# A change to a kernel

A Trainium2 kernel in Tile for eight cores. Each change is traced through the code before it is run; then its result is given, and at the end why.

## The inputs

From the reference program:

~~~python
D_MODEL = 1024
BATCH = 1
SEQ = 512
DEPTH = 1
N_META = 16
FOURIER_GROUPS = 4
FOURIER_GROUP_DIM = 128
FOURIER_WIDTH = FOURIER_GROUPS * FOURIER_GROUP_DIM
CONV_HEADS = 8
CONV_HEAD_DIM = 64
CONV_WIDTH = CONV_HEADS * CONV_HEAD_DIM
CONV_TAPS = 3
N_BRANCHES = 2
D_FF = 2816
RMS_EPS = 1e-6
IN_COLS = FOURIER_WIDTH + 3 * CONV_WIDTH + N_BRANCHES * D_MODEL
DILATED_PATTERNS = ((128, 1), (512, 4), (2048, 16))
N_GROUPS = len(DILATED_PATTERNS)
HEADS_PER_GROUP = 4
N_HEADS_A = N_GROUPS * HEADS_PER_GROUP
HEAD_DIM = 128
QKV_WIDTH = N_HEADS_A * HEAD_DIM
ATTN_OUT = HEADS_PER_GROUP * HEAD_DIM
CONV_DIM = D_MODEL
CONV_WIDTH_2 = 31
FFN_CONV_WIDTH = 3
N_BUCKETS = 32
MAX_DISTANCE = 2048
IN_WIDTH = 3 * QKV_WIDTH + 2 * CONV_DIM + 2 * D_MODEL
LN_EPS = 1e-5
NEG_INF = -1e30
_drawn_inputs = setup_float32
def setup_float32(seed=0):
    out = dict(first_inputs(seed))
    for name, value in second_inputs(seed + 1).items():
        if name != "x":
            out[name + "_2"] = value
    return out
def setup_float32(seed=0):
    import zlib
    import numpy as np
    out = dict(_drawn_inputs(seed))
    spreads = {}
    factors = {'b_gates': 8.0,
     'conv_b_mix': 7.19,
     'g_mix_post': 3.018,
     'g_ffn_pre': 2.872,
     'conv_b_ffn': 5.981,
     'g_ffn_post': 14.79,
     'b_gate_2': 38.48,
     'conv_ln_b_2': 55.926,
     'ffn_conv_b_2': 23.197,
     'rel_bias_2': 3.258,
     'conv_dw_b_2': 31.187,
     'conv_ln_g_2': 23.206,
     'norm_mix_pre_2': 4.672,
     'norm_mix_post_2': 17.342,
     'norm_ffn_pre_2': 4.257,
     'norm_ffn_post_2': 19.8}
    for name, (base, spread) in spreads.items():
        noise = np.random.default_rng([zlib.crc32(name.encode()), seed]).standard_normal(out[name].shape)
        drawn = base * np.exp(spread * noise) if base else spread * noise
        out[name] = __import__('jax').numpy.asarray(drawn.astype(out[name].dtype))
    for name, factor in factors.items():
        out[name] = (out[name] * factor).astype(out[name].dtype)
    return out
def setup_inputs():
    return {k: jnp.asarray(v).astype(jnp.bfloat16) for k, v in setup_float32(0).items()}
~~~

## The kernel

This version passes the check below.

~~~python
import numpy as np
import ml_dtypes
import concourse.bass as bass
from concourse import mybir
BF = mybir.dt.bfloat16
F32 = mybir.dt.float32
ALU = mybir.AluOpType
ACTF = mybir.ActivationFunctionType
AX = mybir.AxisListType
ET = mybir.EngineType
D = 1024
L1 = 528
NEG = -1e30
GROUP = [list(range(8))]
def input_shard_spec():
    return {
        "w_down": (None, ("core_a", "core_b", "hbm"), None),
        "w_down_2": (None, ("core_a", "core_b", "hbm"), None),
    }
def _bf(a):
    return np.ascontiguousarray(np.asarray(a, np.float32)).astype(ml_dtypes.bfloat16)
def _dft_tables():
    c = np.arange(128)
    ang = 2 * np.pi * ((c[:, None] * c[None, :]) % 128) / 128
    feat = np.concatenate([np.cos(ang), np.sin(ang)], 1) / np.sqrt(128.0)
    t = np.arange(L1)
    seq = np.zeros((2, L1, 2, 264))
    for hf in range(2):
        tp = (15 + 64 * np.arange(8)[:, None] + 33 * hf + np.arange(33)[None, :]).reshape(-1)
        a = 2 * np.pi * ((t[:, None] * tp[None, :]) % L1) / L1
        seq[hf, :, 0] = np.cos(a) / np.sqrt(L1)
        seq[hf, :, 1] = -np.sin(a) / np.sqrt(L1)
    return _bf(feat), _bf(seq.reshape(2 * L1, 528))
def _bucket(dist):
    d = np.maximum(dist, 1).astype(np.float32)
    large = 16 + (np.log(d / np.float32(16)) / np.float32(np.log(2048 / 16)) * np.float32(16)).astype(np.int32)
    large = np.minimum(large, 31)
    return np.where(dist < 16, dist, large)
def _bias_tables():
    dist = 543 - np.arange(800)
    valid = dist >= 0
    b = _bucket(np.maximum(dist, 0))
    onehot = np.zeros((32, 800))
    onehot[b[valid], np.arange(800)[valid]] = 1.0
    mask = np.full((3, 800), NEG)
    mask[0][valid & (dist <= 128)] = 0.0
    mask[1][valid & (dist % 4 == 0)] = 0.0
    mask[2][valid & (dist % 16 == 0)] = 0.0
    return _bf(onehot), _bf(mask)
def kernel(tc, ins, outs):
    nc = tc.nc
    out = outs[0]
    pid = nc.partition_id()
    hf = pid % 2
    g4 = pid // 2
    feat_np, seq_np = _dft_tables()
    onehot_np, mask_np = _bias_tables()
    feat_d = nc.inline_tensor(feat_np, name="feat_tab")
    seq_d = nc.inline_tensor(seq_np, name="seq_tab")
    onehot_d = nc.inline_tensor(onehot_np, name="onehot_tab")
    bmask_d = nc.inline_tensor(mask_np, name="bmask_tab")
    ident_d = nc.inline_tensor(_bf(np.concatenate([np.eye(128), np.eye(128)[::-1]], 1)), name="ident_tab")
    bvec_d = nc.dram_tensor("bvec_scratch", [3, 768], BF)
    sb = tc.sbuf_pool(name="sb", bufs=1)
    psp = tc.psum_pool(name="ps", bufs=8)
    with sb as P, psp as PS:
        def T(shape, dt, name, tag=None):
            return P.tile(shape, dt, name=name, tag=tag or name)
        def bank(dt=F32):
            return PS.tile([128, 512 if dt == F32 else 1024], dt, name="bank", tag="bank")
        mm = nc.tensor.matmul
        V = nc.vector
        A = nc.scalar
        G = nc.gpsimd
        def bc(ap, shape):
            return ap.to_broadcast(shape)
        idf = T([128, 256], BF, "ident")
        ident = idf[:, 0:128]
        flip = idf[:, 128:256]
        ones = T([128, 128], BF, "ones")
        eps6 = T([128, 1], F32, "eps6")
        eps5 = T([128, 1], F32, "eps5")
        V.memset(ones[:], 1.0)
        V.memset(eps6[:], 1e-6)
        V.memset(eps5[:], 1e-5)
        xt = T([128, 5, D], BF, "xt", "xt")
        x2 = ins["x"][0]
        for i in range(4):
            (nc.sync if i % 2 == 0 else nc.scalar).dma_start(out=xt[:, i, :], in_=x2[128 * i:128 * i + 128, :])
        nc.sync.dma_start(out=xt[0:16, 4, :], in_=ins["meta_tokens"][:, :])
        nc.scalar.dma_start(out=idf[:], in_=ident_d[:, :])
        v0 = T([14, 128], BF, "v0")
        def vrow(dst, row, src, n):
            G.dma_start(out=dst[row:row + n, :], in_=src)
        def r8(name):
            return ins[name][0].rearrange("(k p) -> k p", p=128)
        vrow(v0, 0, r8("g_mix_pre"), 8)
        def wcols(t, src, off, n):
            nc.sync.dma_start(
                out=t, in_=src[:, bass.ds(off, n)].rearrange("(k p) n -> p k n", p=128)
            )
        w1 = ins["w_in"][0]
        w1s = {}
        w1t = T([128, 6, 8, 128], BF, "w1t", "w1t")
        for nm, off in (("u", g4 * 128), ("c", g4 * 128 + 512), ("v", g4 * 128 + 1536), ("b", g4 * 128 + 1024),
                        ("g0", pid * 128 + 2048), ("g1", pid * 128 + 3072)):
            w1s[nm] = w1t[:, len(w1s)]
            wcols(w1s[nm], w1, off, 128)
        for i in range(2):
            vrow(v0, 8 + i, ins["b_gates"][:, bass.ds(pid * 128 + 1024 * i, 128)], 1)
        vrow(v0, 10, ins["conv_w_mix"][0][:, bass.ds(g4 * 128, 128)], 3)
        vrow(v0, 13, ins["conv_b_mix"][:, bass.ds(g4 * 128, 128)], 1)
        feat = T([128, 256], BF, "feat")
        nc.scalar.dma_start(out=feat[:], in_=feat_d[:, :])
        seq = T([128, 5, 2, 264], BF, "seq")
        nc.sync.dma_start(
            out=seq[:, 0:4], in_=seq_d[bass.ds(hf * L1, 512), :].rearrange("(i p) (a t) -> p i a t", p=128, a=2)
        )
        nc.sync.dma_start(
            out=seq[0:16, 4], in_=seq_d[bass.ds(hf * L1 + 512, 16), :].rearrange("p (a t) -> p a t", a=2)
        )
        xo = T([66, D], BF, "xo")
        V.memset(xo[64:66, :], 0.0)
        nc.sync.dma_start(out=xo[0:1, :], in_=ins["meta_tokens"][15:16, :])
        nc.sync.dma_start(out=xo[1:65, :], in_=x2[bass.ds(pid * 64, 64), :])
        def wfull(src, kt, name, tag):
            t = T([128, kt, D], BF, name, tag)
            nc.sync.dma_start(out=t[:], in_=src.rearrange("(k p) n -> p k n", p=128))
            return t
        def wup_load(src, name):
            t = T([128, 8, 2, 352], BF, name, "wup")
            for a in range(2):
                nc.sync.dma_start(
                    out=t[:, :, a, :],
                    in_=src[:, bass.ds(pid * 352 + 2816 * a, 352)].rearrange("(k p) n -> p k n", p=128),
                )
            return t
        def wdown_load(src, name):
            t = T([128, 3, D], BF, name, "wdown")
            nc.sync.dma_start(out=t[:, 0:2, :], in_=src[0:256, :].rearrange("(k p) n -> p k n", p=128))
            nc.sync.dma_start(out=t[0:96, 2, :], in_=src[256:352, :])
            return t
        wf = wfull(ins["w_fourier"][0], 4, "wf", "w4a")
        wc = wfull(ins["w_conv_out"][0], 4, "wc", "w4b")
        wo1 = wfull(ins["w_out"][0], 8, "wo1", "w8")
        wup1 = wup_load(ins["w_up"][0], "wup1")
        wdn1 = wdown_load(ins["w_down"][0], "wdn1")
        v1 = T([106, 128], BF, "v1")
        gnames = ["g_mix_post", "g_ffn_pre", "g_ffn_post", "norm_mix_pre_2", "norm_mix_post_2", "norm_ffn_pre_2",
                  "norm_ffn_post_2", "conv_ln_g_2", "conv_ln_b_2"]
        for i, nm in enumerate(gnames):
            vrow(v1, 8 * i, r8(nm), 8)
        vrow(v1, 72, ins["conv_dw_w_2"][0][:, bass.ds(pid * 128, 128)], 31)
        vrow(v1, 103, ins["conv_dw_b_2"][:, bass.ds(pid * 128, 128)], 1)
        for i in range(2):
            vrow(v1, 104 + i, ins["b_gate_2"][:, bass.ds(pid * 128 + 1024 * i, 128)], 1)
        v2 = T([16, 352], BF, "v2")
        for b, (wn, bn) in enumerate((("conv_w_ffn", "conv_b_ffn"), ("ffn_conv_w_2", "ffn_conv_b_2"))):
            for a in range(2):
                G.dma_start(out=v2[8 * b + 4 * a:8 * b + 4 * a + 3, :], in_=ins[wn][0][:, bass.ds(pid * 352 + 2816 * a, 352)])
                G.dma_start(out=v2[8 * b + 4 * a + 3:8 * b + 4 * a + 4, :], in_=ins[bn][:, bass.ds(pid * 352 + 2816 * a, 352)])
        relb = T([32, 12], BF, "relb")
        G.dma_start(out=relb[:], in_=ins["rel_bias_2"][:, :])
        onehot = T([32, 768], BF, "onehot")
        G.dma_start(out=onehot[:], in_=onehot_d[:, bass.ds(32 - hf * 32, 768)])
        bmask = T([3, 768], BF, "bmask")
        G.dma_start(out=bmask[:], in_=bmask_d[:, bass.ds(32 - hf * 32, 768)])
        w2 = ins["w_in_2"][0]
        w2q = None
        w2k = T([128, 8, 3, 128], BF, "w2k")
        w2v = T([128, 8, 3, 128], BF, "w2v")
        w2r = {nm: T([128, 8, 128], BF, "w2" + nm) for nm in ("cv", "cg", "ga", "gc")}
        for nm, off in (("cv", 4608), ("cg", 5632)):
            wcols(w2r[nm][:], w2, pid * 128 + off, 128)
        for t, base in ((w2k, 1536), (w2v, 3072),):
            for g in range(3):
                wcols(t[:, :, g, :], w2, g4 * 128 + (base + 512 * g), 128)
        for nm, off in (("ga", 6656), ("gc", 7680)):
            wcols(w2r[nm][:], w2, pid * 128 + off, 128)
        wpw = wfull(ins["conv_pw_w_2"][0], 8, "wpw", "w8b")
        def a2a(dst, src, pattern):
            with tc.collective(replica_groups=GROUP, shared_outs=[dst], sems=1) as cc:
                inc = cc.remote_dma_broadcast_einops(dst, src, remote_sem=cc.sems[0], rearrange=pattern)
                cc.wait_inc(cc.sems[0], inc, acquire=[dst])
        def agather(dst, src, pattern):
            with tc.collective(replica_groups=GROUP, shared_outs=[dst], sems=1) as cc:
                inc = cc.remote_dma_broadcast_einops(dst, src, remote_sem=cc.sems[0], repeat=pattern)
                cc.wait_inc(cc.sems[0], inc, acquire=[dst])
        ss = T([128, 5], F32, "ss")
        V.memset(ss[:], 1024.0)
        junk = T([128, D], BF, "junk", "fT")
        for i in range(5):
            n = 128 if i < 4 else 16
            A.activation(junk[:n, :], xt[:n, i, :], ACTF.Square, accum_out=ss[:n, i:i + 1])
        std0 = T([128, 5], F32, "std0")
        A.activation(std0[:], ss[:], ACTF.Sqrt, bias=eps6[:], scale=1.0 / D)
        rst0 = T([128, 5], F32, "rst0")
        V.reciprocal(rst0[:], std0[:])
        xn = xt
        for i in range(5):
            n = 128 if i < 4 else 16
            V.tensor_scalar(xn[:n, i, :], xt[:n, i, :], rst0[:n, i:i + 1], None, ALU.mult)
        def transpose_vec(src, rows, cols, name):
            ps = bank(BF)
            nc.tensor.transpose(ps[:cols, :rows], src, ident[:rows, :rows])
            t = T([128, rows], F32, name)
            V.tensor_copy(t[:cols, :], ps[:cols, :rows])
            return t
        c0 = transpose_vec(v0[:], 14, 128, "c0")
        hT = T([128, 8, 530], BF, "hT", "big_e")
        V.memset(hT[:, :, 528:530], 0.0)
        for dt in range(8):
            ps = bank(BF)
            for i in (4, 0, 1, 2, 3):
                n = 128 if i < 4 else 16
                col = 0 if i == 4 else 16 + 128 * i
                nc.tensor.transpose(ps[:, col:col + n], xn[:n, i, 128 * dt:128 * dt + 128], ident[:n, :n])
            if dt % 2 == 0:
                A.activation(hT[:, dt, 0:528], ps[:, 0:528], ACTF.Copy, scale=c0[:, dt:dt + 1])
            else:
                V.tensor_scalar(hT[:, dt, 0:528], ps[:, 0:528], c0[:, dt:dt + 1], None, ALU.mult)
        def win(base, steps):
            return bass.AP(base.tensor, base.offset, [list(base.ap[0])] + [list(s) for s in steps])
        hTw = T([128, 8, 8, 35], BF, "hTw")
        for k in range(8):
            V.tensor_copy(hTw[:, k], win(hT[:, k, bass.ds(hf * 33 + 14, 483)], [(64, 8), (1, 35)]))
        uT = T([128, L1], BF, "uT", "ubuf0")
        for h in range(2):
            ps = bank()
            for k in range(8):
                mm(ps[:, :264], w1s["u"][:, k, :], hT[:, k, 264 * h:264 * h + 264], start=k == 0, stop=k == 7)
            A.activation(uT[:, 264 * h:264 * h + 264], ps[:, :264], ACTF.Copy)
        pq = T([128, 5, 256], BF, "pq", "kT")
        for i0 in (0, 2, 4):
            ps = bank()
            for i in range(i0, min(i0 + 2, 5)):
                n = 128 if i < 4 else 16
                mm(ps[:n, 256 * (i - i0):256 * (i - i0) + 256], uT[:, 128 * i:128 * i + n], feat[:], start=True, stop=True)
            if i0 < 4:
                V.tensor_copy(pq[:, i0:i0 + 2, :], ps[:, :].rearrange("p (a b) -> p a b", a=2))
            else:
                V.tensor_copy(pq[:16, 4, :], ps[:16, :256])
        s1 = T([128, 8, 198], BF, "s1")
        hg1 = {}
        def cvb(nm, a, n):
            ps = bank()
            w = n * 8
            for k in range(8):
                mm(ps[:, :w], w1s[nm][:, k, :], hTw[:, k, :, a:a + n], start=k == 0, stop=k == 7)
            return ps[:, :w].rearrange("p (s f) -> p s f", s=8)
        pc = cvb("c", 0, 35)
        csb = T([128, 8, 35], F32, "csb", "uacc0")
        A.activation(csb[:], pc, ACTF.Copy)
        pv = cvb("v", 0, 35)
        cv = T([128, 8, 35], F32, "cv", "uacc2")
        V.tensor_tensor(cv[:], csb[:], pv, ALU.mult)
        acc = T([128, 8, 33], F32, "acc1", "uacc1")
        V.tensor_scalar(acc[:], cv[:, :, 0:33], c0[:, 10:11], c0[:, 13:14], ALU.mult, ALU.add)
        V.scalar_tensor_tensor(acc[:], cv[:, :, 1:34], c0[:, 11:12], acc[:], ALU.mult, ALU.add)
        V.scalar_tensor_tensor(acc[:], cv[:, :, 2:35], c0[:, 12:13], acc[:], ALU.mult, ALU.add)
        pb = cvb("b", 1, 33)
        V.tensor_tensor(s1[:, :, 33:66], acc[:], pb, ALU.mult)
        psy = bank()
        for i in range(5):
            n = 128 if i < 4 else 16
            for a in range(2):
                mm(psy[:, :264], pq[:n, i, 128 * a:128 * a + 128], seq[:n, i, a, :], start=(i == 0 and a == 0), stop=(i == 4 and a == 1))
        V.tensor_copy(s1[:, :, 0:33], psy[:, :264].rearrange("p (s f) -> p s f", s=8))
        for gi in range(2):
            for h in range(2):
                ps = bank()
                for k in range(8):
                    mm(ps[:, :264], w1s["g%d" % gi][:, k, :], win(hT[:, k, 15 + 256 * h:15 + 256 * h + 258], [(64, 4), (1, 66)]),
                       start=k == 0, stop=k == 7)
                A.activation(s1[:, 4 * h:4 * h + 4, 66 + 66 * gi:132 + 66 * gi], ps[:, :264].rearrange("p (s f) -> p s f", s=4),
                             ACTF.Sigmoid, bias=c0[:, 8 + gi:9 + gi])
        e1 = T([128, 8, 198], BF, "e1")
        a2a(e1[:], s1[:], "R p S f -> S p R f")
        c1 = transpose_vec(v1[:], 106, 128, "c1")
        def gv(name):
            i = gnames.index(name)
            return c1[:, 8 * i:8 * i + 8]
        c2 = T([128, 3, 16], F32, "c2")
        for i, n in enumerate((128, 128, 96)):
            ps = bank(BF)
            nc.tensor.transpose(ps[:n, :16], v2[:, 128 * i:128 * i + n], ident[:16, :16])
            V.tensor_copy(c2[:n, i, :], ps[:n, :16])
        res = T([128, 8, 66], F32, "res", "resA")
        for q in range(2):
            ps = bank(BF)
            for d4 in range(4):
                dt = 4 * q + d4
                nc.tensor.transpose(ps[:, 66 * d4:66 * d4 + 66], xo[:, 128 * dt:128 * dt + 128], ident[:66, :66])
            V.tensor_copy(res[:, 4 * q:4 * q + 4, :], ps[:, :264].rearrange("p (a b) -> p a b", a=4))
        def stat(sq, n, eps, name):
            ps = bank()
            for k in range(8):
                mm(ps[:, :n], ones[:], sq[:, k, :], start=k == 0, stop=k == 7)
            st = T([128, n], F32, name + "s", "std%d" % n)
            A.activation(st[:], ps[:, :n], ACTF.Sqrt, bias=eps[:], scale=1.0 / D)
            rs = T([128, n], F32, name + "r", "rstd%d" % n)
            V.reciprocal(rs[:], st[:])
            return rs
        def post_norm_add(halves, n, gpost, res_in, name, res_off=0):
            sq = T([128, 8, n], BF, name + "sq", "sq")
            t1 = T([128, 8, n], F32, name + "t1", "tC")
            for h in range(2):
                A.activation(sq[:, 4 * h:4 * h + 4, :], halves[h], ACTF.Square)
                V.tensor_tensor(t1[:, 4 * h:4 * h + 4, :], halves[h], bc(gpost[:, 4 * h:4 * h + 4].unsqueeze(2), [128, 4, n]), ALU.mult)
            rs = stat(sq, n, eps6, name)
            V.tensor_tensor(t1[:], t1[:], bc(rs[:].unsqueeze(1), [128, 8, n]), ALU.mult)
            new = T([128, 8, n], F32, name + "res", {"n1": "resB", "n3": "resA", "n5": "resB", "n7": "resA"}[name])
            V.tensor_tensor(new[:], t1[:], res_in, ALU.add)
            return new
        def pre_norm(r, n, gpre, dst, name):
            sq = T([128, 8, n], BF, name + "sq", "sq")
            A.activation(sq[:], r[:], ACTF.Square)
            hg = T([128, 8, n], F32, name + "hg", "tD")
            G.tensor_tensor(hg[:], r[:], bc(gpre.unsqueeze(2), [128, 8, n]), ALU.mult)
            rs = stat(sq, n, eps6, name)
            V.tensor_tensor(dst, hg[:], bc(rs[:].unsqueeze(1), [128, 8, n]), ALU.mult)
        def tok_mm(w, kts, rhs, n):
            halves = []
            for h in range(2):
                ps = bank()
                for d4 in range(4):
                    dt = 4 * h + d4
                    for k in range(kts):
                        mm(ps[:, n * d4:n * d4 + n], w[:, k, 128 * dt:128 * dt + 128], rhs(k), start=k == 0, stop=k == kts - 1)
                halves.append(ps[:, :4 * n].rearrange("p (a b) -> p a b", a=4))
            return halves
        ya = tok_mm(wf, 4, lambda k: e1[:, 2 * k:2 * k + 2, 0:33], 66)
        yb = tok_mm(wc, 4, lambda k: e1[:, 2 * k:2 * k + 2, 33:66], 66)
        mg1 = T([128, 8, 66], BF, "mg1", "mg")
        ma = T([128, 8, 66], F32, "ma1", "tA")
        mb = T([128, 8, 66], F32, "mb1", "tB")
        for h in range(2):
            sl = slice(4 * h, 4 * h + 4)
            V.tensor_tensor(ma[:, sl, :], e1[:, sl, 66:132], ya[h], ALU.mult)
            V.tensor_tensor(mb[:, sl, :], e1[:, sl, 132:198], yb[h], ALU.mult)
            V.tensor_tensor(mg1[:, sl, :], ma[:, sl, :], mb[:, sl, :], ALU.add)
        mx = tok_mm(wo1, 8, lambda k: mg1[:, k, :], 66)
        r1 = post_norm_add(mx, 66, gv("g_mix_post"), res[:], "n1")
        h2 = T([128, 8, 66], BF, "h2", "hs")
        pre_norm(r1, 66, gv("g_ffn_pre"), h2[:], "n2")
        e2 = T([128, 8, 8, 66], BF, "e2", "big_e")
        agather(e2[:].rearrange("p r k f -> p r (k f)"), h2[:].rearrange("p k f -> p (k f)"), "R p f -> S p R f")
        def ffn(wup, wdn, rhs, n, evac, blk, name):
            fT = T([128, 3, 512], BF, name + "f", "fT")
            msz = (128, 128, 96)
            for i in range(3):
                m = msz[i]
                accs = []
                for a in range(2):
                    buf = T([128, 514], BF, name + "buf%d%d" % (i, a), "ubuf%d" % (2 * (i % 2) + a))
                    for h in range(2):
                        ps = bank()
                        for k in range(8):
                            mm(ps[:m, :4 * n], wup[:, k, a, 128 * i:128 * i + m], rhs(k, h), start=k == 0, stop=k == 7)
                        evac(buf, ps, m, h)
                    cc = c2[:, i, 8 * blk + 4 * a:8 * blk + 4 * a + 4]
                    ac = T([128, 512], F32, name + "acc%d%d" % (i, a), "uacc%d" % (2 * (i % 2) + a))
                    G.tensor_scalar(ac[:m, :], buf[:m, 0:512], cc[:m, 0:1], cc[:m, 3:4], ALU.mult, ALU.add)
                    V.scalar_tensor_tensor(ac[:m, :], buf[:m, 1:513], cc[:m, 1:2], ac[:m, :], ALU.mult, ALU.add)
                    V.scalar_tensor_tensor(ac[:m, :], buf[:m, 2:514], cc[:m, 2:3], ac[:m, :], ALU.mult, ALU.add)
                    accs.append(ac)
                ge = T([128, 512], BF, name + "ge%d" % i, "ge%d" % (i % 2))
                A.activation(ge[:m, :], accs[0][:m, :], ACTF.Gelu_apprx_tanh)
                V.tensor_tensor(fT[:m, i, :], ge[:m, :], accs[1][:m, :], ALU.mult)
            sd = T([128, 8, 8, 64], BF, name + "sd", "xt")
            for dt in range(8):
                ps = bank()
                for i in range(3):
                    m = msz[i]
                    mm(ps[:, :], wdn[:m, i, 128 * dt:128 * dt + 128], fT[:m, i, :], start=i == 0, stop=i == 2)
                src = ps[:, :].rearrange("p (s f) -> p s f", s=8)
                if dt % 2 == 0:
                    A.activation(sd[:, :, dt, :], src, ACTF.Copy)
                else:
                    V.tensor_copy(sd[:, :, dt, :], src)
            rd = T([128, 8, 8, 64], BF, name + "rd", "big_r")
            a2a(rd[:].rearrange("p r k f -> p r (k f)"), sd[:].rearrange("p s k f -> p s (k f)"), "R p S f -> S p R f")
            halves = []
            for h in range(2):
                ps = bank()
                for r in range(8):
                    mm(ps[:, :256], ident[:], rd[:, r, 4 * h:4 * h + 4, :].rearrange("p k f -> p (k f)"), start=r == 0, stop=r == 7)
                halves.append(ps[:, :256].rearrange("p (a b) -> p a b", a=4))
            return halves
        def evac1(buf, ps, m, h):
            v = ps[:m, :264].rearrange("p (s f) -> p s f", s=4)
            A.activation(buf[:m, 1 + 256 * h:257 + 256 * h].rearrange("p (s f) -> p s f", s=4), v[:, :, 1:65], ACTF.Copy)
            if h == 0:
                V.tensor_copy(buf[:m, 0:1], v[:, 0, 0:1])
            else:
                V.memset(buf[:m, 513:514], 0.0)
        def evac2(buf, ps, m, h):
            A.activation(buf[:m, 2 + 256 * h:258 + 256 * h], ps[:m, :256], ACTF.Copy)
            if h == 0:
                V.memset(buf[:m, 0:2], 0.0)
        f1 = ffn(wup1, wdn1, lambda k, h: e2[:, 4 * h:4 * h + 4, k, :], 66, evac1, 0, "f1")
        r2 = post_norm_add(f1, 64, gv("g_ffn_post"), r1[:, :, 1:65], "n3")
        h3 = T([128, 8, 64], BF, "h3", "hs")
        pre_norm(r2, 64, gv("norm_mix_pre_2"), h3[:], "n4")
        e4 = T([128, 8, 8, 64], BF, "e4", "big_e")
        agather(e4[:].rearrange("p r k f -> p r (k f)"), h3[:].rearrange("p k f -> p (k f)"), "R p f -> S p R f")
        wat = wfull(ins["w_attn_out_2"][0], 4, "wat", "w4a")
        w2q = T([128, 8, 3, 128], BF, "w2q", "w4b")
        for g in range(3):
            wcols(w2q[:, :, g, :], w2, g4 * 128 + 512 * g, 128)
        wo2 = wfull(ins["w_out_2"][0], 8, "wo2", "w8")
        wup2 = wup_load(ins["w_up_2"][0], "wup2")
        wdn2 = wdown_load(ins["w_down_2"][0], "wdn2")
        bv = T([3, 768], BF, "bv")
        for h in range(2):
            ps = bank()
            rel3 = win(relb[:, bass.ds(g4, 9)], [(4, 3)])
            mm(ps[:3, :384], rel3, onehot[:, 384 * h:384 * h + 384], start=True, stop=True)
            V.tensor_tensor(bv[:, 384 * h:384 * h + 384], ps[:3, :384], bmask[:, 384 * h:384 * h + 384], ALU.add)
        nc.sync.dma_start(out=bvec_d[:, :], in_=bv[:])
        KR = {(0, 0): (0, 256), (0, 1): (0, 256), (0, 2): (0, 256), (1, 0): (128, 384), (1, 1): (0, 512), (1, 2): (0, 512)}
        btab = {}
        for (t, g), (k0, kn) in KR.items():
            bt = T([128, kn], BF, "bt%d%d" % (t, g))
            o = 288 - 256 * t + k0
            base = bvec_d[g:g + 1, o:o + 1]
            nc.sync.dma_start(out=bt[:], in_=bass.AP(base.tensor, base.offset, [[64, 4], [1, 32], [1, kn]]))
            btab[t, g] = bt
        diag = T([128, 31, 128], BF, "diag", "w1t")
        for k in range(31):
            G.tensor_scalar(diag[:, k, :], ident[:], c1[:, 72 + k:73 + k], 0.0, ALU.mult, ALU.add)
        def proj(w, rhs, n=512):
            ps = bank()
            for k in range(8):
                mm(ps[:, :n], w(k), rhs(k), start=k == 0, stop=k == 7)
            return ps
        full = lambda k: e4[:, :, k, :]
        s5 = T([128, 8, 224], BF, "s5", "s1")
        pg = proj(lambda k: w2r["cg"][:, k, :], full)
        sg = T([128, 512], F32, "sg", "uacc0")
        A.activation(sg[:], pg[:, :], ACTF.Sigmoid)
        pvv = proj(lambda k: w2r["cv"][:, k, :], full)
        cb = T([128, 542], BF, "cb")
        V.memset(cb[:, 0:30], 0.0)
        V.tensor_tensor(cb[:, 30:542], sg[:], pvv[:, :], ALU.mult)
        for i, nm in enumerate(("ga", "gc")):
            ps = proj(lambda k: w2r[nm][:, k, :], full)
            A.activation(s5[:, :, 96 + 64 * i:160 + 64 * i], ps[:, :].rearrange("p (s f) -> p s f", s=8), ACTF.Sigmoid,
                         bias=c1[:, 104 + i:105 + i])
        hq = T([128, 8, 8, 32], BF, "hq", "hTw")
        V.tensor_copy(hq[:].rearrange("p s k f -> p (s k) f"), e4[:].rearrange("p s k f -> p (s k) f")[:, :, bass.ds(hf * 32, 32)])
        h3T = T([128, 8, 8, 64], BF, "h3T", "big_r")
        for k2 in range(2):
            V.tensor_copy(h3T[:, 4 * k2:4 * k2 + 4].rearrange("p k r f -> p r k f"), e4[:, :, 4 * k2:4 * k2 + 4, :])
        kT = T([128, 3, 512], BF, "kT")
        qT = T([128, 3, 256], BF, "qT")
        vt = T([128, 4, 384], BF, "vt")
        for g in range(3):
            ps = proj(lambda k: w2k[:, k, g, :], full)
            A.activation(kT[:, g, :], ps[:, :], ACTF.Copy)
            ps = proj(lambda k: w2q[:, k, g, :], lambda k: hq[:, :, k, :], 256)
            V.tensor_scalar(qT[:, g, :], ps[:, :256], float(128 ** -0.5), None, ALU.mult)
        for i in range(4):
            ps = bank()
            for k in range(8):
                mm(ps[:, :384], h3T[:, k, 2 * i:2 * i + 2, :].rearrange("p r f -> p (r f)"), w2v[:, k].rearrange("p g n -> p (g n)"), start=k == 0, stop=k == 7)
            V.tensor_copy(vt[:, i, :], ps[:, :384])
        ptt = T([128, 2, 11, 128], BF, "ptt", "seq")
        for t in range(2):
            banks = []
            mxs = T([128, 3], F32, "mxs%d" % t)
            for g in range(3):
                k0, kn = KR[t, g]
                ps = bank()
                mm(ps[:, :kn], flip[:], btab[t, g][:], start=True, stop=False)
                mm(ps[:, :kn], qT[:, g, 128 * t:128 * t + 128], kT[:, g, k0:k0 + kn], start=False, stop=True)
                V.reduce_max(mxs[:, g:g + 1], ps[:, :kn], AX.X)
                banks.append(ps)
            ngm = T([128, 1], F32, "ngm%d" % t)
            V.tensor_reduce(ngm[:], mxs[:], AX.X, ALU.max, negate=True)
            sums = T([128, 3], F32, "sums%d" % t)
            tiles = []
            pt = ptt[:, t]
            for g in range(3):
                k0, kn = KR[t, g]
                pr = T([128, 512], BF, "pr%d%d" % (t, g), "pr%d" % g)
                A.activation(pr[:, :kn], banks[g][:, :kn], ACTF.Exp, bias=ngm[:], accum_out=sums[:, g:g + 1])
                pst = bank(BF)
                nk = kn // 128
                for b in range(nk):
                    nc.tensor.transpose(pst[:, 128 * b:128 * b + 128], pr[:, 128 * b:128 * b + 128], ident[:])
                V.tensor_copy(pt[:, len(tiles):len(tiles) + nk, :], pst[:, :kn].rearrange("p (a b) -> p a b", a=nk))
                for b in range(nk):
                    tiles.append((g, k0 // 128 + b))
            den = T([128, 1], F32, "den%d" % t)
            V.reduce_sum(den[:], sums[:], AX.X)
            rden = T([128, 1], F32, "rden%d" % t)
            V.reciprocal(rden[:], den[:])
            po = bank()
            for i, (g, kb) in enumerate(tiles):
                mm(po[:, :128], pt[:, i, :], vt[:, kb, 128 * g:128 * g + 128], start=i == 0, stop=i == len(tiles) - 1)
            ob = T([128, 128], BF, "ob%d" % t)
            V.tensor_scalar(ob[:], po[:, :128], rden[:], None, ALU.mult)
            pot = bank(BF)
            nc.tensor.transpose(pot[:, :128], ob[:], ident[:])
            V.tensor_copy(s5[:, 4 * t:4 * t + 4, 0:32], pot[:, :128].rearrange("p (s f) -> p s f", s=4))
        psc = bank()
        for k in range(31):
            mm(psc[:, :], diag[:, k, :], cb[:, k:k + 512], start=k == 0, stop=k == 30)
        A.activation(s5[:, :, 32:96], psc[:, :].rearrange("p (s f) -> p s f", s=8), ACTF.Identity, bias=c1[:, 103:104])
        e5 = T([128, 8, 224], BF, "e5", "e1")
        a2a(e5[:], s5[:], "R p S f -> S p R f")
        craw = e5[:, :, 32:96]
        psm = bank()
        for k in range(8):
            mm(psm[:, :64], ones[:], craw[:, k, :], start=k == 0, stop=k == 7)
        mean = T([128, 64], F32, "mean")
        A.activation(mean[:], psm[:, :64], ACTF.Copy, scale=1.0 / D)
        xc = T([128, 8, 64], F32, "xc", "tA")
        V.tensor_tensor(xc[:], craw, bc(mean[:].unsqueeze(1), [128, 8, 64]), ALU.subtract)
        sqc = T([128, 8, 64], BF, "sqc", "sq")
        A.activation(sqc[:], xc[:], ACTF.Square)
        xg = T([128, 8, 64], F32, "xg", "tB")
        G.tensor_tensor(xg[:], xc[:], bc(gv("conv_ln_g_2").unsqueeze(2), [128, 8, 64]), ALU.mult)
        rsc = stat(sqc, 64, eps5, "ln")
        V.tensor_tensor(xg[:], xg[:], bc(rsc[:].unsqueeze(1), [128, 8, 64]), ALU.mult)
        V.tensor_tensor(xg[:], xg[:], bc(gv("conv_ln_b_2").unsqueeze(2), [128, 8, 64]), ALU.add)
        cs = T([128, 8, 64], BF, "cs")
        A.activation(cs[:], xg[:], ACTF.Silu)
        ya2 = tok_mm(wat, 4, lambda k: e5[:, 2 * k:2 * k + 2, 0:32], 64)
        yc2 = tok_mm(wpw, 8, lambda k: cs[:, k, :], 64)
        mg2 = T([128, 8, 64], BF, "mg2", "mg")
        ma2 = T([128, 8, 64], F32, "ma2", "tA")
        mb2 = T([128, 8, 64], F32, "mb2", "tB")
        for h in range(2):
            sl = slice(4 * h, 4 * h + 4)
            V.tensor_tensor(ma2[:, sl, :], e5[:, sl, 96:160], ya2[h], ALU.mult)
            V.tensor_tensor(mb2[:, sl, :], e5[:, sl, 160:224], yc2[h], ALU.mult)
            V.tensor_tensor(mg2[:, sl, :], ma2[:, sl, :], mb2[:, sl, :], ALU.add)
        mx2 = tok_mm(wo2, 8, lambda k: mg2[:, k, :], 64)
        r3 = post_norm_add(mx2, 64, gv("norm_mix_post_2"), r2[:], "n5")
        h4 = T([128, 8, 64], BF, "h4", "hs")
        pre_norm(r3, 64, gv("norm_ffn_pre_2"), h4[:], "n6")
        e6 = T([128, 8, 8, 64], BF, "e6", "big_e")
        agather(e6[:].rearrange("p r k f -> p r (k f)"), h4[:].rearrange("p k f -> p (k f)"), "R p f -> S p R f")
        f2 = ffn(wup2, wdn2, lambda k, h: e6[:, 4 * h:4 * h + 4, k, :], 64, evac2, 1, "f2")
        r4 = post_norm_add(f2, 64, gv("norm_ffn_post_2"), r3[:], "n7")
        rb = T([128, 8, 64], BF, "rb")
        A.activation(rb[:], r4[:], ACTF.Copy)
        ps = bank(BF)
        for dt in range(8):
            nc.tensor.transpose(ps[:64, 128 * dt:128 * dt + 128], rb[:, dt, :], ident[:])
        fin = T([64, D], BF, "fin", "xo")
        V.tensor_copy(fin[:], ps[:64, :])
        ef = T([64, 8, D], BF, "ef", "w8")
        agather(ef[:], fin[:], "R p f -> S p R f")
        nc.sync.dma_start(out=out[0].rearrange("(r p) f -> p r f", p=64), in_=ef[:])
~~~

## The check

Each version is built for the chip and then run in the instruction-level simulator with its race detector on. The run must end, and the outputs must be finite and agree with the reference within bounds. A version can fail by a data race, a semaphore race, a deadlock, NaN or inf, wrong values, a read of memory that it has not written, or a refusal by the build. The simulator fills memory that was never written with NaN and refuses most reads of bytes that still belong to an earlier tile. Tile gives a tile its slot at its first write; tiles of one tag take their slots in the order in which the code first writes them, while other ready work may be reordered; a deadlock over slots is found when the kernel is built. The race detector takes semaphore waits and drains, with what follows from them, as order. Queue order serves between TensorE's matmuls and transposes, except in the row-tile case below; on another engine it does not order a compute instruction's write after an earlier compute instruction's read, whatever the distance. It also counts as data races, when nothing orders them, two engines on one PSUM bank and 32-partition quadrant, reads included; two matmuls from different row tiles of one tiling mode into one bank and quadrant; and two Pool instructions in which different Q7 cores both read or both write the same 16 partitions, the cores being counted from each operand's start partition. A wait on an engine's compute instruction covers its earlier compute instructions. Most reads of SBUF or PSUM bytes last written under another tensor's name are refused, padding included.

## Change 1, to the kernel above

~~~diff
--- before.py
+++ after.py
@@ -4,6 +4,7 @@
 from concourse import mybir
 BF = mybir.dt.bfloat16
 F32 = mybir.dt.float32
+HF = mybir.dt.float16
 ALU = mybir.AluOpType
 ACTF = mybir.ActivationFunctionType
 AX = mybir.AxisListType
@@ -30,7 +31,7 @@
         a = 2 * np.pi * ((t[:, None] * tp[None, :]) % L1) / L1
         seq[hf, :, 0] = np.cos(a) / np.sqrt(L1)
         seq[hf, :, 1] = -np.sin(a) / np.sqrt(L1)
-    return _bf(feat), _bf(seq.reshape(2 * L1, 528))
+    return feat.astype(np.float16), seq.reshape(2 * L1, 528).astype(np.float16)
 def _bucket(dist):
     d = np.maximum(dist, 1).astype(np.float32)
     large = 16 + (np.log(d / np.float32(16)) / np.float32(np.log(2048 / 16)) * np.float32(16)).astype(np.int32)
@@ -76,11 +77,10 @@
             return ap.to_broadcast(shape)
         idf = T([128, 256], BF, "ident")
         ident = idf[:, 0:128]
+        identh = T([128, 128], HF, "identh")
         flip = idf[:, 128:256]
-        ones = T([128, 128], BF, "ones")
         eps6 = T([128, 1], F32, "eps6")
         eps5 = T([128, 1], F32, "eps5")
-        V.memset(ones[:], 1.0)
         V.memset(eps6[:], 1e-6)
         V.memset(eps5[:], 1e-5)
         xt = T([128, 5, D], BF, "xt", "xt")
@@ -89,6 +89,9 @@
             (nc.sync if i % 2 == 0 else nc.scalar).dma_start(out=xt[:, i, :], in_=x2[128 * i:128 * i + 128, :])
         nc.sync.dma_start(out=xt[0:16, 4, :], in_=ins["meta_tokens"][:, :])
         nc.scalar.dma_start(out=idf[:], in_=ident_d[:, :])
+        V.tensor_copy(identh[:], ident)
+        onesh = T([128, 128], HF, "onesh")
+        V.memset(onesh[:], 1.0)
         v0 = T([14, 128], BF, "v0")
         def vrow(dst, row, src, n):
             G.dma_start(out=dst[row:row + n, :], in_=src)
@@ -110,9 +113,9 @@
             vrow(v0, 8 + i, ins["b_gates"][:, bass.ds(pid * 128 + 1024 * i, 128)], 1)
         vrow(v0, 10, ins["conv_w_mix"][0][:, bass.ds(g4 * 128, 128)], 3)
         vrow(v0, 13, ins["conv_b_mix"][:, bass.ds(g4 * 128, 128)], 1)
-        feat = T([128, 256], BF, "feat")
+        feat = T([128, 256], HF, "feat")
         nc.scalar.dma_start(out=feat[:], in_=feat_d[:, :])
-        seq = T([128, 5, 2, 264], BF, "seq")
+        seq = T([128, 5, 2, 264], HF, "seq")
         nc.sync.dma_start(
             out=seq[:, 0:4], in_=seq_d[bass.ds(hf * L1, 512), :].rearrange("(i p) (a t) -> p i a t", p=128, a=2)
         )
@@ -196,7 +199,7 @@
         A.activation(std0[:], ss[:], ACTF.Sqrt, bias=eps6[:], scale=1.0 / D)
         rst0 = T([128, 5], F32, "rst0")
         V.reciprocal(rst0[:], std0[:])
-        xn = xt
+        xn = T([128, 5, D], HF, "xn", "w8b")
         for i in range(5):
             n = 128 if i < 4 else 16
             V.tensor_scalar(xn[:n, i, :], xt[:n, i, :], rst0[:n, i:i + 1], None, ALU.mult)
@@ -207,30 +210,30 @@
             V.tensor_copy(t[:cols, :], ps[:cols, :rows])
             return t
         c0 = transpose_vec(v0[:], 14, 128, "c0")
-        hT = T([128, 8, 530], BF, "hT", "big_e")
+        hT = T([128, 8, 530], HF, "hT", "big_e")
         V.memset(hT[:, :, 528:530], 0.0)
         for dt in range(8):
-            ps = bank(BF)
+            ps = bank(HF)
             for i in (4, 0, 1, 2, 3):
                 n = 128 if i < 4 else 16
                 col = 0 if i == 4 else 16 + 128 * i
-                nc.tensor.transpose(ps[:, col:col + n], xn[:n, i, 128 * dt:128 * dt + 128], ident[:n, :n])
+                nc.tensor.transpose(ps[:, col:col + n], xn[:n, i, 128 * dt:128 * dt + 128], identh[:n, :n])
             if dt % 2 == 0:
                 A.activation(hT[:, dt, 0:528], ps[:, 0:528], ACTF.Copy, scale=c0[:, dt:dt + 1])
             else:
                 V.tensor_scalar(hT[:, dt, 0:528], ps[:, 0:528], c0[:, dt:dt + 1], None, ALU.mult)
         def win(base, steps):
             return bass.AP(base.tensor, base.offset, [list(base.ap[0])] + [list(s) for s in steps])
-        hTw = T([128, 8, 8, 35], BF, "hTw")
+        hTw = T([128, 8, 8, 35], HF, "hTw")
         for k in range(8):
             V.tensor_copy(hTw[:, k], win(hT[:, k, bass.ds(hf * 33 + 14, 483)], [(64, 8), (1, 35)]))
-        uT = T([128, L1], BF, "uT", "ubuf0")
+        uT = T([128, L1], HF, "uT", "ubuf0")
         for h in range(2):
             ps = bank()
             for k in range(8):
                 mm(ps[:, :264], w1s["u"][:, k, :], hT[:, k, 264 * h:264 * h + 264], start=k == 0, stop=k == 7)
             A.activation(uT[:, 264 * h:264 * h + 264], ps[:, :264], ACTF.Copy)
-        pq = T([128, 5, 256], BF, "pq", "kT")
+        pq = T([128, 5, 256], HF, "pq", "kT")
         for i0 in (0, 2, 4):
             ps = bank()
             for i in range(i0, min(i0 + 2, 5)):
@@ -240,7 +243,7 @@
                 V.tensor_copy(pq[:, i0:i0 + 2, :], ps[:, :].rearrange("p (a b) -> p a b", a=2))
             else:
                 V.tensor_copy(pq[:16, 4, :], ps[:16, :256])
-        s1 = T([128, 8, 198], BF, "s1")
+        s1 = T([128, 8, 198], HF, "s1")
         hg1 = {}
         def cvb(nm, a, n):
             ps = bank()
@@ -274,7 +277,7 @@
                        start=k == 0, stop=k == 7)
                 A.activation(s1[:, 4 * h:4 * h + 4, 66 + 66 * gi:132 + 66 * gi], ps[:, :264].rearrange("p (s f) -> p s f", s=4),
                              ACTF.Sigmoid, bias=c0[:, 8 + gi:9 + gi])
-        e1 = T([128, 8, 198], BF, "e1")
+        e1 = T([128, 8, 198], HF, "e1")
         a2a(e1[:], s1[:], "R p S f -> S p R f")
         c1 = transpose_vec(v1[:], 106, 128, "c1")
         def gv(name):
@@ -295,14 +298,14 @@
         def stat(sq, n, eps, name):
             ps = bank()
             for k in range(8):
-                mm(ps[:, :n], ones[:], sq[:, k, :], start=k == 0, stop=k == 7)
+                mm(ps[:, :n], onesh[:], sq[:, k, :], start=k == 0, stop=k == 7)
             st = T([128, n], F32, name + "s", "std%d" % n)
             A.activation(st[:], ps[:, :n], ACTF.Sqrt, bias=eps[:], scale=1.0 / D)
             rs = T([128, n], F32, name + "r", "rstd%d" % n)
             V.reciprocal(rs[:], st[:])
             return rs
         def post_norm_add(halves, n, gpost, res_in, name, res_off=0):
-            sq = T([128, 8, n], BF, name + "sq", "sq")
+            sq = T([128, 8, n], HF, name + "sq", "sq")
             t1 = T([128, 8, n], F32, name + "t1", "tC")
             for h in range(2):
                 A.activation(sq[:, 4 * h:4 * h + 4, :], halves[h], ACTF.Square)
@@ -313,7 +316,7 @@
             V.tensor_tensor(new[:], t1[:], res_in, ALU.add)
             return new
         def pre_norm(r, n, gpre, dst, name):
-            sq = T([128, 8, n], BF, name + "sq", "sq")
+            sq = T([128, 8, n], HF, name + "sq", "sq")
             A.activation(sq[:], r[:], ACTF.Square)
             hg = T([128, 8, n], F32, name + "hg", "tD")
             G.tensor_tensor(hg[:], r[:], bc(gpre.unsqueeze(2), [128, 8, n]), ALU.mult)
@@ -331,7 +334,7 @@
             return halves
         ya = tok_mm(wf, 4, lambda k: e1[:, 2 * k:2 * k + 2, 0:33], 66)
         yb = tok_mm(wc, 4, lambda k: e1[:, 2 * k:2 * k + 2, 33:66], 66)
-        mg1 = T([128, 8, 66], BF, "mg1", "mg")
+        mg1 = T([128, 8, 66], HF, "mg1", "mg")
         ma = T([128, 8, 66], F32, "ma1", "tA")
         mb = T([128, 8, 66], F32, "mb1", "tB")
         for h in range(2):
@@ -341,18 +344,18 @@
             V.tensor_tensor(mg1[:, sl, :], ma[:, sl, :], mb[:, sl, :], ALU.add)
         mx = tok_mm(wo1, 8, lambda k: mg1[:, k, :], 66)
         r1 = post_norm_add(mx, 66, gv("g_mix_post"), res[:], "n1")
-        h2 = T([128, 8, 66], BF, "h2", "hs")
+        h2 = T([128, 8, 66], HF, "h2", "hs")
         pre_norm(r1, 66, gv("g_ffn_pre"), h2[:], "n2")
-        e2 = T([128, 8, 8, 66], BF, "e2", "big_e")
+        e2 = T([128, 8, 8, 66], HF, "e2", "big_e")
         agather(e2[:].rearrange("p r k f -> p r (k f)"), h2[:].rearrange("p k f -> p (k f)"), "R p f -> S p R f")
         def ffn(wup, wdn, rhs, n, evac, blk, name):
-            fT = T([128, 3, 512], BF, name + "f", "fT")
+            fT = T([128, 3, 512], HF, name + "f", "fT")
             msz = (128, 128, 96)
             for i in range(3):
                 m = msz[i]
                 accs = []
                 for a in range(2):
-                    buf = T([128, 514], BF, name + "buf%d%d" % (i, a), "ubuf%d" % (2 * (i % 2) + a))
+                    buf = T([128, 514], HF, name + "buf%d%d" % (i, a), "ubuf%d" % (2 * (i % 2) + a))
                     for h in range(2):
                         ps = bank()
                         for k in range(8):
@@ -364,10 +367,10 @@
                     V.scalar_tensor_tensor(ac[:m, :], buf[:m, 1:513], cc[:m, 1:2], ac[:m, :], ALU.mult, ALU.add)
                     V.scalar_tensor_tensor(ac[:m, :], buf[:m, 2:514], cc[:m, 2:3], ac[:m, :], ALU.mult, ALU.add)
                     accs.append(ac)
-                ge = T([128, 512], BF, name + "ge%d" % i, "ge%d" % (i % 2))
+                ge = T([128, 512], HF, name + "ge%d" % i, "ge%d" % (i % 2))
                 A.activation(ge[:m, :], accs[0][:m, :], ACTF.Gelu_apprx_tanh)
                 V.tensor_tensor(fT[:m, i, :], ge[:m, :], accs[1][:m, :], ALU.mult)
-            sd = T([128, 8, 8, 64], BF, name + "sd", "xt")
+            sd = T([128, 8, 8, 64], HF, name + "sd", "xt")
             for dt in range(8):
                 ps = bank()
                 for i in range(3):
@@ -378,13 +381,13 @@
                     A.activation(sd[:, :, dt, :], src, ACTF.Copy)
                 else:
                     V.tensor_copy(sd[:, :, dt, :], src)
-            rd = T([128, 8, 8, 64], BF, name + "rd", "big_r")
+            rd = T([128, 8, 8, 64], HF, name + "rd", "big_r")
             a2a(rd[:].rearrange("p r k f -> p r (k f)"), sd[:].rearrange("p s k f -> p s (k f)"), "R p S f -> S p R f")
             halves = []
             for h in range(2):
                 ps = bank()
                 for r in range(8):
-                    mm(ps[:, :256], ident[:], rd[:, r, 4 * h:4 * h + 4, :].rearrange("p k f -> p (k f)"), start=r == 0, stop=r == 7)
+                    mm(ps[:, :256], identh[:], rd[:, r, 4 * h:4 * h + 4, :].rearrange("p k f -> p (k f)"), start=r == 0, stop=r == 7)
                 halves.append(ps[:, :256].rearrange("p (a b) -> p a b", a=4))
             return halves
         def evac1(buf, ps, m, h):
@@ -400,9 +403,9 @@
                 V.memset(buf[:m, 0:2], 0.0)
         f1 = ffn(wup1, wdn1, lambda k, h: e2[:, 4 * h:4 * h + 4, k, :], 66, evac1, 0, "f1")
         r2 = post_norm_add(f1, 64, gv("g_ffn_post"), r1[:, :, 1:65], "n3")
-        h3 = T([128, 8, 64], BF, "h3", "hs")
+        h3 = T([128, 8, 64], HF, "h3", "hs")
         pre_norm(r2, 64, gv("norm_mix_pre_2"), h3[:], "n4")
-        e4 = T([128, 8, 8, 64], BF, "e4", "big_e")
+        e4 = T([128, 8, 8, 64], HF, "e4", "big_e")
         agather(e4[:].rearrange("p r k f -> p r (k f)"), h3[:].rearrange("p k f -> p (k f)"), "R p f -> S p R f")
         wat = wfull(ins["w_attn_out_2"][0], 4, "wat", "w4a")
         w2q = T([128, 8, 3, 128], BF, "w2q", "w4b")
@@ -435,26 +438,26 @@
                 mm(ps[:, :n], w(k), rhs(k), start=k == 0, stop=k == 7)
             return ps
         full = lambda k: e4[:, :, k, :]
-        s5 = T([128, 8, 224], BF, "s5", "s1")
+        s5 = T([128, 8, 224], HF, "s5", "s1")
         pg = proj(lambda k: w2r["cg"][:, k, :], full)
         sg = T([128, 512], F32, "sg", "uacc0")
         A.activation(sg[:], pg[:, :], ACTF.Sigmoid)
         pvv = proj(lambda k: w2r["cv"][:, k, :], full)
-        cb = T([128, 542], BF, "cb")
+        cb = T([128, 542], HF, "cb")
         V.memset(cb[:, 0:30], 0.0)
         V.tensor_tensor(cb[:, 30:542], sg[:], pvv[:, :], ALU.mult)
         for i, nm in enumerate(("ga", "gc")):
             ps = proj(lambda k: w2r[nm][:, k, :], full)
             A.activation(s5[:, :, 96 + 64 * i:160 + 64 * i], ps[:, :].rearrange("p (s f) -> p s f", s=8), ACTF.Sigmoid,
                          bias=c1[:, 104 + i:105 + i])
-        hq = T([128, 8, 8, 32], BF, "hq", "hTw")
+        hq = T([128, 8, 8, 32], HF, "hq", "hTw")
         V.tensor_copy(hq[:].rearrange("p s k f -> p (s k) f"), e4[:].rearrange("p s k f -> p (s k) f")[:, :, bass.ds(hf * 32, 32)])
-        h3T = T([128, 8, 8, 64], BF, "h3T", "big_r")
+        h3T = T([128, 8, 8, 64], HF, "h3T", "big_r")
         for k2 in range(2):
             V.tensor_copy(h3T[:, 4 * k2:4 * k2 + 4].rearrange("p k r f -> p r k f"), e4[:, :, 4 * k2:4 * k2 + 4, :])
-        kT = T([128, 3, 512], BF, "kT")
-        qT = T([128, 3, 256], BF, "qT")
-        vt = T([128, 4, 384], BF, "vt")
+        kT = T([128, 3, 512], HF, "kT")
+        qT = T([128, 3, 256], HF, "qT")
+        vt = T([128, 4, 384], HF, "vt")
         for g in range(3):
             ps = proj(lambda k: w2k[:, k, g, :], full)
             A.activation(kT[:, g, :], ps[:, :], ACTF.Copy)
@@ -465,7 +468,7 @@
             for k in range(8):
                 mm(ps[:, :384], h3T[:, k, 2 * i:2 * i + 2, :].rearrange("p r f -> p (r f)"), w2v[:, k].rearrange("p g n -> p (g n)"), start=k == 0, stop=k == 7)
             V.tensor_copy(vt[:, i, :], ps[:, :384])
-        ptt = T([128, 2, 11, 128], BF, "ptt", "seq")
+        ptt = T([128, 2, 11, 128], HF, "ptt", "seq")
         for t in range(2):
             banks = []
             mxs = T([128, 3], F32, "mxs%d" % t)
@@ -483,12 +486,12 @@
             pt = ptt[:, t]
             for g in range(3):
                 k0, kn = KR[t, g]
-                pr = T([128, 512], BF, "pr%d%d" % (t, g), "pr%d" % g)
+                pr = T([128, 512], HF, "pr%d%d" % (t, g), "pr%d" % g)
                 A.activation(pr[:, :kn], banks[g][:, :kn], ACTF.Exp, bias=ngm[:], accum_out=sums[:, g:g + 1])
-                pst = bank(BF)
+                pst = bank(HF)
                 nk = kn // 128
                 for b in range(nk):
-                    nc.tensor.transpose(pst[:, 128 * b:128 * b + 128], pr[:, 128 * b:128 * b + 128], ident[:])
+                    nc.tensor.transpose(pst[:, 128 * b:128 * b + 128], pr[:, 128 * b:128 * b + 128], identh[:])
                 V.tensor_copy(pt[:, len(tiles):len(tiles) + nk, :], pst[:, :kn].rearrange("p (a b) -> p a b", a=nk))
                 for b in range(nk):
                     tiles.append((g, k0 // 128 + b))
@@ -499,37 +502,37 @@
             po = bank()
             for i, (g, kb) in enumerate(tiles):
                 mm(po[:, :128], pt[:, i, :], vt[:, kb, 128 * g:128 * g + 128], start=i == 0, stop=i == len(tiles) - 1)
-            ob = T([128, 128], BF, "ob%d" % t)
+            ob = T([128, 128], HF, "ob%d" % t)
             V.tensor_scalar(ob[:], po[:, :128], rden[:], None, ALU.mult)
-            pot = bank(BF)
-            nc.tensor.transpose(pot[:, :128], ob[:], ident[:])
+            pot = bank(HF)
+            nc.tensor.transpose(pot[:, :128], ob[:], identh[:])
             V.tensor_copy(s5[:, 4 * t:4 * t + 4, 0:32], pot[:, :128].rearrange("p (s f) -> p s f", s=4))
         psc = bank()
         for k in range(31):
             mm(psc[:, :], diag[:, k, :], cb[:, k:k + 512], start=k == 0, stop=k == 30)
         A.activation(s5[:, :, 32:96], psc[:, :].rearrange("p (s f) -> p s f", s=8), ACTF.Identity, bias=c1[:, 103:104])
-        e5 = T([128, 8, 224], BF, "e5", "e1")
+        e5 = T([128, 8, 224], HF, "e5", "e1")
         a2a(e5[:], s5[:], "R p S f -> S p R f")
         craw = e5[:, :, 32:96]
         psm = bank()
         for k in range(8):
-            mm(psm[:, :64], ones[:], craw[:, k, :], start=k == 0, stop=k == 7)
+            mm(psm[:, :64], onesh[:], craw[:, k, :], start=k == 0, stop=k == 7)
         mean = T([128, 64], F32, "mean")
         A.activation(mean[:], psm[:, :64], ACTF.Copy, scale=1.0 / D)
         xc = T([128, 8, 64], F32, "xc", "tA")
         V.tensor_tensor(xc[:], craw, bc(mean[:].unsqueeze(1), [128, 8, 64]), ALU.subtract)
-        sqc = T([128, 8, 64], BF, "sqc", "sq")
+        sqc = T([128, 8, 64], HF, "sqc", "sq")
         A.activation(sqc[:], xc[:], ACTF.Square)
         xg = T([128, 8, 64], F32, "xg", "tB")
         G.tensor_tensor(xg[:], xc[:], bc(gv("conv_ln_g_2").unsqueeze(2), [128, 8, 64]), ALU.mult)
         rsc = stat(sqc, 64, eps5, "ln")
         V.tensor_tensor(xg[:], xg[:], bc(rsc[:].unsqueeze(1), [128, 8, 64]), ALU.mult)
         V.tensor_tensor(xg[:], xg[:], bc(gv("conv_ln_b_2").unsqueeze(2), [128, 8, 64]), ALU.add)
-        cs = T([128, 8, 64], BF, "cs")
+        cs = T([128, 8, 64], HF, "cs")
         A.activation(cs[:], xg[:], ACTF.Silu)
         ya2 = tok_mm(wat, 4, lambda k: e5[:, 2 * k:2 * k + 2, 0:32], 64)
         yc2 = tok_mm(wpw, 8, lambda k: cs[:, k, :], 64)
-        mg2 = T([128, 8, 64], BF, "mg2", "mg")
+        mg2 = T([128, 8, 64], HF, "mg2", "mg")
         ma2 = T([128, 8, 64], F32, "ma2", "tA")
         mb2 = T([128, 8, 64], F32, "mb2", "tB")
         for h in range(2):
@@ -539,9 +542,9 @@
             V.tensor_tensor(mg2[:, sl, :], ma2[:, sl, :], mb2[:, sl, :], ALU.add)
         mx2 = tok_mm(wo2, 8, lambda k: mg2[:, k, :], 64)
         r3 = post_norm_add(mx2, 64, gv("norm_mix_post_2"), r2[:], "n5")
-        h4 = T([128, 8, 64], BF, "h4", "hs")
+        h4 = T([128, 8, 64], HF, "h4", "hs")
         pre_norm(r3, 64, gv("norm_ffn_pre_2"), h4[:], "n6")
-        e6 = T([128, 8, 8, 64], BF, "e6", "big_e")
+        e6 = T([128, 8, 8, 64], HF, "e6", "big_e")
         agather(e6[:].rearrange("p r k f -> p r (k f)"), h4[:].rearrange("p k f -> p (k f)"), "R p f -> S p R f")
         f2 = ffn(wup2, wdn2, lambda k, h: e6[:, 4 * h:4 * h + 4, k, :], 64, evac2, 1, "f2")
         r4 = post_norm_add(f2, 64, gv("norm_ffn_post_2"), r3[:], "n7")
~~~

### Trace

Step 1. The hunks in order.
- `HF` is a new dtype name.
- `_dft_tables` returns fp16 arrays.
- `identh` is added, `ones` is removed, `onesh` is added, and `V.tensor_copy(identh[:], ident)` is added.
- `feat` and `seq` become HF.
- `xn` changes from an alias of `xt` to a new tile `T([128, 5, D], HF, "xn", "w8b")`.
- `hT` (big_e), its transpose banks, `hTw`, `uT` (ubuf0), `pq` (kT), `s1` and `e1` become HF.
- `stat` reads `onesh`; both `sq` tiles, `mg1`, `h2` and `e2` become HF.
- In `ffn`, `fT`, `buf`, `ge`, `sd` and `rd` become HF, and the reduction uses `identh`.
- `h3`, `e4`, `s5`, `cb`, `hq`, `h3T`, `kT`, `qT`, `vt`, `ptt`, `pr`, `pst`, `ob`, `pot`, `e5`, `sqc`, `cs`, `mg2`, `h4` and `e6` become HF.

Step 2. Tables and loads. `feat_d` is fp16 into an HF `feat`, and `seq_d` is fp16 into an HF `seq`. A cast during DMA is allowed only from GpSimd according to the Trainium skill's DMA page, and these loads are issued from scalar and sync. Source and destination dtypes match, so there is no cast. The collectives pair `e1`/`s1`, `e2`/`h2`, `rd`/`sd`, `e4`/`h3`, `e5`/`s5` and `e6`/`h4`, all HF to HF. `ef`/`fin` stays BF to BF.

Step 3. New constants. Who writes `identh` before its first read? `nc.scalar.dma_start(out=idf[:], ...)` is issued before `V.tensor_copy(identh[:], ident)`, and Tile tracks the read after write. `onesh` is set to 1.0 by `V.memset(onesh[:], 1.0)` over all 128x128. Does any reader of `ones` remain? The two users were `stat` and `psm`, and both now name `onesh`.

Step 4. Transposes. A PE transpose writes its input dtype uncast, so each output must match its input.
- `xn` HF goes to `bank(HF)` with `identh`; `pr` to `pst`, and `ob` to `pot`, do likewise.
- `v0`, `v1`, `v2`, `xo` and `rb` are BF with BF banks and `ident`.
- `bank(HF)` takes the `else 1024` arm: 1024 x 2 = 2048 bytes, one bank.

All are consistent.

Step 5. Mixed matmuls. `mm(ps[:, :264], w1s["u"][:, k, :], hT[...])` has a bf16 stationary and an fp16 moving operand, as do `wup`, `diag` with `cb`, and others. Would the builder refuse such a pair? The Trainium skill does not say. Both operands are 2-byte and accumulation is fp32. No printed line shows a refusal, so this stays an open risk.

Step 6. fp16 range. Overflow needs a magnitude above 65504, so a squared operand above about 256. The candidates are `sq` of branch outputs before normalisation, and `sq` of r3, whose gains carry factors of 14.79 and 17.342. If the base gains are near 1, a spread of about sqrt(14.79² + 17.342²) = 22.8 gives five-sigma values near 114, and a square near 13000. The base draws (`first_inputs`, `second_inputs`) are left out, so this cannot be closed exactly. The mask value -1e30 stays in `bmask`, `bv` and `btab`, all BF, and reaches an F32 bank; `pr` is exp of a non-positive number, at most 1.

Step 7. The tag of `xn`. Which other tiles carry "w8b"? `wpw = wfull(ins["conv_pw_w_2"][0], 8, "wpw", "w8b")`. The pool is `tc.sbuf_pool(name="sb", bufs=1)`, so the tag has one slot. `wpw` is 8 x 1024 x 2 = 16384 bytes per partition and `xn` is 5 x 1024 x 2 = 10240, so size is no obstacle and the slot stays at 16384.

Step 8. Which is first written first? `wfull` contains the `nc.sync.dma_start(out=t[:], ...)` that first writes `wpw`, and the call stands before `def a2a`. The first write to `xn` is `V.tensor_scalar(xn[:n, i, :], xt[:n, i, :], ...)` at i=0, after `ss`, `std0` and `rst0`. Tiles of one tag are first written in code order, so `wpw` takes the single slot and `xn` waits for its release.

Step 9. When is `wpw` released? A release depends on all of its accessors. Its only reader is `yc2 = tok_mm(wpw, 8, lambda k: cs[:, k, :], 64)`: h=0, d4=0, k=0 is the first matmul, and h=1, d4=3, k=7 the last. Each of the 64 also reads `cs`.

Step 10. Can `cs` exist without `xn`? Backwards, `cs` comes from `xg`, that from `xc`, and that from `e5` through `craw`. `e5` is received from `s5`, whose columns 32:96 come from `cb`, which comes from `e4`. `e4` comes from `h3`, `r2`, `f1`, `e2`, `h2`, `r1`, `mx`, `mg1` and `e1`, then `s1`. `s1` is filled from `hT` and `hTw`, and `hT` from `nc.tensor.transpose(..., xn[:n, i, ...], identh[:n, :n])`. So `yc2` needs `xn` to have been written.

Step 11. Might the scheduler put the write of `xn` ahead of the load of `wpw`? Other ready work may be reordered, but first writes within one tag keep code order. The circle is: write of `xn` waits for the release of `wpw`, which waits for `yc2`, then `cs`, then `hT`, then `xn`. With one buffer there is no second slot to break it. Before the change `xn = xt` needed no slot, and `wpw` was alone in "w8b".

Step 12. The other shared tags keep their old order: "xt" goes from `xt` to `sd`, "big_e" from `hT` through `e2` and `e4` to `e6`, "kT" from `pq` to `kT`, and "seq" from `seq` to `ptt`. Only dtypes of equal width changed there. `identh` and `onesh` replace `ones`, for a net growth of 256 bytes per partition.

Step 13. Weighing. The cycle over the one slot of "w8b" holds on every schedule and would be found when the kernel is built, before any value is computed. The fp16 range question could matter only in a run. A dtype refusal of the mixed matmuls could come earlier, but no shown rule supports it. The expected failure is a deadlock over slots.

Verdict before the run: it deadlocks (chance of passing: 3 in 100).

### Result

The version deadlocked.

~~~text
concourse.bass_interp.DeadlockException: Deadlock detected!
Tile xn_216 (needed by I-217, InstTensorScalarPtr from kernel.py::205) is waiting for a slot of tag 'w8b' of pool 'sb' (bufs=1); all of that tag's slots are held by wpw_202.
Tile wat_919 (needed by I-920, InstDMACopy from kernel.py::131) is waiting for a slot of tag 'w4a' of pool 'sb' (bufs=1); all of that tag's slots are held by wf_145.
Tile w2q_921 (needed by I-922, InstDMACopy from kernel.py::102) is waiting for a slot of tag 'w4b' of pool 'sb' (bufs=1); all of that tag's slots are held by wc_147.
Tile wo2_925 (needed by I-926, InstDMACopy from kernel.py::131) is waiting for a slot of tag 'w8' of pool 'sb' (bufs=1); all of that tag's slots are held by wo1_149.
Tile wdn2_930 (needed by I-931, InstDMACopy from kernel.py::143) is waiting for a slot of tag 'wdown' of pool 'sb' (bufs=1); all of that tag's slots are held by wdn1_154.
If the tiles on a line above must be live at the same time, raise bufs= for their tag or give some of them another tag.
Core 0, ins I-229, InstMatmult from kernel.py::220 deadlocked waiting for instruction I-221, InstTensorScalarPtr from kernel.py::205 to complete in instruction I-229
Core 0, ins I-230, InstMatmult from kernel.py::220 deadlocked waiting for instruction I-217, InstTensorScalarPtr from kernel.py::205 to complete in instruction I-230
Core 0, ins I-230, InstMatmult from kernel.py::220 deadlocked waiting for instruction I-229, InstMatmult from kernel.py::220 to start in instruction I-230
Core 0, ins I-231, InstMatmult from kernel.py::220 deadlocked waiting for instruction I-229, InstMatmult from kernel.py::220 to start in instruction I-231
Core 0, ins I-232, InstMatmult from kernel.py::220 deadlocked waiting for instruction I-231, InstMatmult from /
~~~

## Trying a fix

Step 11 found this circle: `xn_216`, needed by I-217 at line 205, waits for the one "w8b" slot that `wpw_202` holds. The four later tile lines follow from it. `xn` needs a slot whose later tenants follow `hT`; "big_r" serves.

~~~diff
--- before.py
+++ after.py
@@ -200,5 +200,5 @@
         rst0 = T([128, 5], F32, "rst0")
         V.reciprocal(rst0[:], std0[:])
-        xn = T([128, 5, D], HF, "xn", "w8b")
+        xn = T([128, 5, D], HF, "xn", "big_r")
         for i in range(5):
             n = 128 if i < 4 else 16
~~~

In "big_r" the order becomes `xn`, `rd`, `h3T`, `rd`; the transposes release `xn` long before the first `rd`, so no circle remains. The slot grows from 8192 to 10240 bytes. A count of all tags gives about 209664 of roughly 212992 bytes; a tag of its own would pass that. Mixed bf16 and fp16 matmuls and the fp16 range of the squares stay open risks, but neither looks likely to fail. Chance of passing: 82 in 100.

The patched version passed the check.

The pass confirms that giving `xn` the "big_r" slot cures the fault; the patched version was not run on a chip. Nothing of the change is given up. No overlap goes either, since the first `rd` depends on `xn` anyway. The price is 2048 more bytes per partition. Calling `wfull` for `wpw` below the transposes of `xn` is another place, and would cost the early load. The space total was counted, not printed by the run.

## Why change 1 failed

The deciding rule, stated with the check, is that tiles of one tag are first written in code order, so where the tag has one slot, a tile with any access that depends on a later tile of its tag never frees the slot. Before the change `xn = xt` took no slot of "w8b", and `wpw` had that tag to itself.

On a chip. The build stops while the instructions are being ordered, so no program exists and nothing reaches a chip.

The trace in hindsight. Steps 7 to 11 decided it: the shared tag, the code order of first writes, the late reader of `wpw`, and the chain from `cs` back to `xn`. Recounted, `wpw` is 16384 bytes and `xn` 10240 per partition, `yc2` has 2 x 4 x 8 = 64 matmuls, and the net growth from the constants is 256 bytes. Step 5 was left open for want of a rule, and step 6 rested on left-out base draws. The patched version keeps the mixed bf16 and fp16 matmuls and the fp16 squares, so its pass settles both doubts for this check and these inputs; other inputs were not run.

To carry over. When a change gives a new tile an existing tag in a one-buffer pool, list that tag's first writes in code order, then check that no access of the earlier tile depends on the later tile, above all where the earlier tile is a weight prefetched long before its use.
